# A change to a kernel

A Trainium2 kernel in raw Bass. Each change is traced through the code before it is run; then its result is given, and at the end why.

## The inputs

From the reference program:

~~~python
D_MODEL = 1024
BATCH = 1
SEQ = 512
DEPTH = 1
GMLP_WIDTH = 512
GMLP_GROUPS = 8
GMLP_HEAD = GMLP_WIDTH // GMLP_GROUPS
CHUNK = 128
S5_WIDTH = 256
S5_GROUP_CH = 16
S5_GROUPS = S5_WIDTH // S5_GROUP_CH
S5_STATE = 64
P_TOTAL = 2 * GMLP_WIDTH + S5_WIDTH + 2 * D_MODEL
N_EXPERTS = 16
CAPACITY_FACTOR = 2
EXPERT_FF = 2048
EPS = 1e-6
D_MIX = D_MODEL
D_LRU = D_MIX // 2
LRU_HEADS = 8
LRU_HEAD_DIM = D_LRU // LRU_HEADS
LRU_CONV = 4
LRU_C = 8.0
D_RET = D_MIX - D_LRU
RET_HEADS = 4
RET_HEAD_DIM = D_RET // RET_HEADS
RET_CHUNK = 128
ROPE_BASE = 10000.0
D_IN = 2 * D_LRU + 4 * D_RET
SPLITS = (D_LRU, 2 * D_LRU, 2 * D_LRU + D_RET, 2 * D_LRU + 2 * D_RET, 2 * D_LRU + 3 * D_RET)
D_FF = 3 * D_MODEL
FFN_CONV = 3
NORM_EPS = 1e-6
_drawn_inputs = setup_inputs
def setup_inputs(seed=0):
    out = dict(first_inputs(seed))
    for name, value in second_inputs(seed + 1).items():
        if name != "x":
            out[name + "_2"] = value
    return out
def setup_inputs(seed=0):
    import zlib
    import numpy as np
    out = dict(_drawn_inputs(seed))
    spreads = {}
    factors = {'b_gate': 5.367,
     'gmlp_ln_g': 4.205,
     'gmlp_ln_b': 3.741,
     's5_lam_re': 64.0,
     's5_b_re': 2.79,
     's5_b_im': 2.812,
     's5_c_im': 2.756,
     's5_b_glu': 8.0,
     'norm2_g': 2.862,
     'lru_gate_a_b_2': 29.639,
     'lru_gate_x_b_2': 8.0,
     'ret_norm_gain_2': 3.051,
     'ffn_conv_b_2': 4.537,
     'lru_norm_gain_2': 2.677}
    for name, (base, spread) in spreads.items():
        noise = np.random.default_rng([zlib.crc32(name.encode()), seed]).standard_normal(out[name].shape)
        drawn = base * np.exp(spread * noise) if base else spread * noise
        out[name] = __import__('jax').numpy.asarray(drawn.astype(out[name].dtype))
    for name, factor in factors.items():
        out[name] = (out[name] * factor).astype(out[name].dtype)
    return out
~~~

## The kernel

This version passes the check below. Parts that the changes do not touch are left out, as marked.

~~~python
import math
from contextlib import ExitStack
import concourse.bass as bass
import concourse.mybir as mybir
import numpy as np
from concourse.alu_op_type import AluOpType as ALU
F32 = mybir.dt.float32
F32R = mybir.dt.float32r
U32 = mybir.dt.uint32
ACT = mybir.ActivationFunctionType
AX = mybir.AxisListType
P = 128
SEQ, D = 512, 1024
NT, KD = SEQ // P, D // P
EPS = 1e-6
GW, NG = 512, 8
SW, SG, SH, SP_ = 256, 16, 16, 64
BL = 8
NB = SEQ // BL
NE, CAP, FF = 16, 64, 2048
LW, RH, HD, FF2 = 512, 4, 128, 3072
# ... lines 22 to 31 left out
C_ID, C_Q, C_ONE, C_I16, C_TOK, C_IOTA, C_MSK = 0, 128, 192, 320, 336, 340, 852
NPRM = 370
P_BG, P_GLU, P_LRE, P_LIM, P_DT, P_SD = 48, 64, 66, 82, 98, 114
P_LCV, P_LGB, P_LAM, P_LG, P_RG, P_FF = 130, 150, 158, 162, 166, 170
P_GX = 362
NSMALL, NCONST = 340, 1876
# ... lines 38 to 85 left out
    more = {
        "small": small, "s5b": s5b, "s5c": s5c,
        "x_t": i["x"][0].T.reshape(KD, P, SEQ).transpose(1, 0, 2),
        "gmlp_ws_t": i["gmlp_w_s"][0].transpose(2, 0, 1),
        "gmlp_bs": np.repeat(bs.transpose(1, 0, 2), 64, axis=0),
        "gmlp_ln": np.concatenate([i["gmlp_ln_g"], i["gmlp_ln_b"]]),
# ... lines 92 to 96 left out
        self.eng, self.sem, self.n, self.base = eng, sem, 0, None
# ... lines 98 to 127 left out
def ffn_up_chunk(w, col, h):
    return w["ffn_up_w_2"][512 * h:512 * h + 512, bass.ds(col, 512)] \
        .rearrange("(k p) n -> p k n", p=P), 4, 512
def ffn_down_chunk(w, row, h):
    return w["ffn_down_w_2"][bass.ds(row, 512), 512 * h:512 * h + 512].rearrange("(k p) n -> p k n", p=P), 4, 512
def build(nc, w, out):
    ctx = ExitStack()
    with ctx:
        BASE = 16512
        def at(name, shape, dt, off):
            return nc.alloc_sbuf_tensor_at(name, shape, dt, offset=BASE + int(off * 1024))
        sems, chains = {}, {}
        def sem(name):
            if name not in sems:
                sems[name] = ctx.enter_context(nc.semaphore(name))
            return sems[name]
# ... lines 144 to 147 left out
        xh = at("xh", [P, KD, SEQ], F32R, 64)
        xl = at("xl", [P, KD, SEQ], F32R, 80)
        cst = at("cst", [P, NSMALL], F32, 96)
        prm = at("prm", [P, NPRM], F32, 97.5)
        gains = prm[:, 0:P_BG].rearrange("p (n k) -> p n k", n=6)
        sm = at("sm", [P, 640], F32, 99)
        B = 102
        xt = at("xt", [P, KD, SEQ], F32, B + 89)
        xin = at("xin", [P, KD, SEQ], F32, B)
        sq = at("sq", [P, KD, SEQ], F32, B + 44)
        rb = at("rb", [P, SEQ], F32, B + 34)
# ... lines 159 to 199 left out
        htk = at("htk", [P, NT, D], F32, B + 73)
        wr = at("wr", [P, KD, NE], F32, B + 32)
# ... lines 202 to 208 stand in the diff
        lg = at("lg", [P, NT, NE], F32, B + 44)
        st = at("st", [P, 4, NT], F32, B + 44.25)
        rtk = st[:, 3, :]
# ... lines 212 to 228 left out
        kr = at("kr", [P, RH, SEQ], F32, B)
        v2 = at("v2", [P, NT, RH * HD], F32, B + 8)
# ... lines 231 to 240 stand in the diff
        qs = at("qs", [P, RH, SEQ], F32, B + 40)
        lx = at("lx", [P, 4, SEQ], F32, B + 48)
        aA = at("aA", [P, 4, SEQ], F32, B + 48)
        ml = at("ml", [P, 4, SEQ], F32R, B + 48)
        xc = at("xc", [P, 4, SEQ], F32, B + 56)
        mh = at("mh", [P, 4, SEQ], F32R, B + 56)
# ... lines 247 to 257 left out
        r4 = at("r4", [P, SEQ], F32, B + 64)
        sq2 = at("sq2", [P, KD, SEQ], F32, B + 66)
# ... lines 260 to 266 stand in the diff
        PP, QQ = 0, 4
        ident = cst[:, C_ID:C_ID + P]
        eps = sm[:, 0:1]
        ones = cst[:, C_ONE:C_ONE + P]
        first = weight_chunks(w)
        NFIRST = len(first)
        NEXP = NFIRST
        NX = 12 * NE
        second = second_chunks(w)
        NFFN = NEXP + len(second)
# ... lines 277 to 288 left out
        def num(n, i, per=1, add=0):
            return n // per + add if i is None else i[0] * (i[1] // per) + (n // per + add)
# ... lines 291 to 298 left out
        def load_chunk(sp, n, i=None, chunk=None):
            src, nk, nn = chunk or chunks[n]
            if n >= NEXP + NRAW:
                sp.wait_ge(sem("lo_done"), num(n, i, 1, 1 - NRAW))
            elif 2 <= n < NFIRST:
                sp.wait_ge(sem("lo_done"), n - 1)
            sp.dma_start(raw[:, raw_slot(n), 0:nk * nn].rearrange("p (k n) -> p k n", k=nk), src) \
                .then_inc(sem(f"raw_in{raw_slot(n)}"), 16)
# ... lines 307 to 312 left out
        def make_hi(act, n, i=None, size=CH):
            if i is None and n in chunks:
                size = chunks[n][1] * chunks[n][2]
            slot, used = ring(n)
            arrived(act, n, i)
            if used > 0:
                act.wait_ge(sem("pe_used"), num(used, i))
            act.activation(hi[slot][:, 0:size], raw[:, raw_slot(n), 0:size], ACT.Copy).then_inc(sem("hi_done"), 1)
        def make_lo(dve, n, i=None, size=CH):
            if i is None and n in chunks:
                size = chunks[n][1] * chunks[n][2]
            slot, used = ring(n)
            dve.wait_ge(sem("hi_done"), num(n, i, 1, 1))
            if used > 0:
                dve.wait_ge(sem("pe_used"), num(used, i))
            dve.tensor_tensor(lo[slot][:, 0:size], raw[:, raw_slot(n), 0:size], hi[slot][:, 0:size].bitcast(F32),
                              ALU.subtract).then_inc(sem("lo_done"), 1)
        def dense(pe, bank, n0, ktiles, ah, al, token_major, nn=512, i=None, between=None):
# ... lines 331 to 356 left out
                mm.then_inc(sem("pe_used"), 1)
                n += 1
        def chunk_mms(pe, n, bank, k0, nk, ah, al, token_major=False, opens=True, closes=True, by_tile=None, each=None,
                      after={}):
            slot = ring(n)[0]
            def one(part, m, kk):
                wt = (hi, lo)[part][slot]
                k = k0 + kk
                if token_major:
                    wv = wt[:, kk * 512:(kk + 1) * 512]
                    ops = [(t[:, k, m * P:(m + 1) * P], wv) for t in ((ah, al), (ah,))[part]]
                else:
                    wv = wt[:, kk * 512 + m * P:kk * 512 + (m + 1) * P]
                    ops = [(wv, t[:, k, :]) for t in ((ah, al), (ah,))[part]]
                for q, (l, r) in enumerate(ops):
                    mm = pe.matmul(ps[:, bank + m, :], l, r, start=(opens and kk == 0 and part == 0 and q == 0),
                                   stop=(closes and part == 1 and kk == nk - 1))
                return mm
            pe.wait_ge(sem("hi_done"), n + 1)
            if by_tile:
                pe.wait_ge(sem("lo_done"), n + 1)
                for kk in range(nk):
                    pe.wait_ge(sem(by_tile[0]), by_tile[1] + kk)
# ... lines 380 to 385 stand in the diff
                    for part in range(2):
                        for kk in range(nk):
                            mm = one(part, m, kk)
                    if m < 3:
                        mm.then_inc(sem(each), 1)
                    if m in after:
                        after[m]()
            else:
                for part in range(2):
                    if part == 1:
                        pe.wait_ge(sem("lo_done"), n + 1)
                    for m in range(4):
                        for kk in range(nk):
                            mm = one(part, m, kk)
                        if (part, m) in after:
                            after[part, m]()
            mm.then_inc(sem("pe_used"), 1)
        def squares(i):
            return (sq, rb) if i < 2 else (sq2, r4)
        def norm_squares(act, i, x, ready, tiles=range(KD)):
            for k in tiles:
# ... lines 407 to 419 stand in the diff
            act.activation(squares(i)[1][:], ps[:, bank, :], ACT.Sqrt, scale=1.0 / D, bias=eps) \
                .then_inc(sem("nrm_rms"), 1)
        def norm_scale(dve, ch, i, x):
            r = squares(i)[1]
            dve.wait_ge(sem("nrm_rms"), NTH[i])
# ... lines 425 to 429 left out
        GB, UB, YB, TB = 0, 2, 4, 5
# ... lines 431 to 455 left out
        def first_pe(pe):
# ... lines 457 to 483 left out
            for k in range(KD):
                pe.wait_ge(sem("xl_done"), k + 1)
                for m in range(4):
# ... lines 487 to 489 left out
                    pe.matmul(o, ah, wh, start=(k == 0), stop=False)
# ... lines 491 to 503 stand in the diff
            pe.wait_ge(sem("sblkg_done"), 1)
# ... lines 505 to 578 left out
        def first_act(act, a):
# ... lines 580 to 587 left out
            a(TY[:, 9, :], TY[:, 3, :], ACT.Exp, scale=8.0).then_inc(sem("exp_done"), 1)
            a(TY[:, 10, :], TY[:, 6, :], ACT.Sin).then_inc(sem("exp_done"), 1)
# ... lines 590 to 599 stand in the diff
            make_hi(act, 3)
            act.wait_ge(sem("pe_used"), 3)
            for t in range(NT):
                a(vg[:, t, :], ps[:, QQ + t, :], ACT.Gelu, scale=rtok[:, t:t + 1]).then_inc(sem("qq_taken"), 1)
# ... lines 604 to 680 left out
        def first_dve(dve, L):
            tt, ts, stt = dve.tensor_tensor, dve.tensor_scalar, dve.scalar_tensor_tensor
            def cmul(o, x, y, t, conj=False, minus=False):
# ... lines 684 to 688 left out
                if minus:
                    L(stt(o[1], o[1], -1.0, t[1], ALU.mult, ALU.subtract))
# ... lines 691 to 696 stand in the diff
# ... lines 697 to 708 left out
                    .then_inc(sem("xl_done"), 1)
# ... lines 710 to 753 left out
            def outputs(q):
# ... lines 755 to 757 left out
                cmul([CL[:, r, gs] for r in range(2)],
                     [PT[:, r, gs].unsqueeze(3).to_broadcast([P, GQ, 9, SH]) for r in range(2)],
# ... lines 760 to 772 stand in the diff
# ... lines 773 to 868 left out
                dve.wait_ge(sem("pe_used"), 14 + 2 * h)
# ... lines 870 to 872 left out
                dve.wait_ge(sem("pe_used"), 15 + 2 * h)
# ... lines 874 to 893 left out
            dve.wait_ge(sem("pe_used"), 19)
# ... lines 895 to 902 left out
                    dve.wait_ge(sem("pe_used"), NFIRST)
                tt(xt[:, 4 + m, :], xt[:, 4 + m, :], ps[:, QQ + m, :], ALU.add).then_inc(sem("x1_done"), 1)
        LB, SB, HB, IB = 0, 1, (2, 3), 4
        def routing_pe(pe):
            def turned(t, half):
                if half or t >= 2:
                    pe.wait_ge(sem("hth_done"), 4 * half + t - 1)
                for k in range(4):
# ... lines 911 to 925 stand in the diff
# ... lines 926 to 934 left out
            chunk_mms(pe, 20, QQ, 4, 4, xh, xl, opens=False, each="x4_ps",
                      after={0: first_logits, 1: lambda: logits(4), 2: lambda: logits(5)})
# ... lines 937 to 949 stand in the diff
# ... lines 950 to 1039 left out
        def experts_act(act, a):
# ... lines 1041 to 1043 left out
            def square(k):
                act.wait_ge(sem("x1_done"), k + 1)
                a(sqx[:, k, :], xt[:, k, :], ACT.Square).then_inc(sem("nrm_sq"), 1)
# ... lines 1047 to 1049 left out
                take_turned(t, 0)
# ... lines 1051 to 1061 stand in the diff
                take_turned(t, 1)
            def take_xe(q, turn):
                act.wait_ge(sem("gx_ps"), turn)
                for k in (2 * q, 2 * q + 1):
                    last = a(xe[:, k, :], ps[:, TB + q % 2, (k % 2) * P:(k % 2 + 1) * P], ACT.Copy,
                             scale=prm[:, P_GX + k:P_GX + k + 1])
# ... lines 1068 to 1072 left out
            def pair(i, last=False):
                for u in range(2):
# ... lines 1075 to 1090 left out
                    for h in range(2):
                        o = 64 * h
                        a(yy[64 * u:64 * u + 64, 512 * h:512 * h + 512], ps[o:o + 64, YB, :], ACT.Copy,
                          scale=cur[o:o + 64, u, 1:2]).then_inc(sem("yy_done"), 1)
# ... lines 1095 to 1098 left out
        def experts_dve(dve, L):
            tt, ts = dve.tensor_tensor, dve.tensor_scalar
            dve.sem_inc(sem("sc_taken"), KD + 1)
# ... lines 1102 to 1113 stand in the diff
            L(dve.tensor_reduce(st[:, 1, :], lg[:], AX.X, ALU.add))
            L(dve.reciprocal(st[:, 2, :], st[:, 1, :]))
            tt(lg[:], lg[:], st[:, 2, :].unsqueeze(2).to_broadcast([P, NT, NE]), ALU.mult).then_inc(sem("pr_done"), 1)
# ... lines 1117 to 1120 left out
            for r in range(CAP // 8):
                src, dst = sc[r % 2], sc[(r + 1) % 2]
# ... lines 1123 to 1153 left out
            def take_scattered(m, turn):
                dve.wait_ge(sem("sc_ps"), turn)
                tt(xt[:, m, :], xt[:, m, :], ps[:, TB + m % 3, :], ALU.add).then_inc(sem("sc_taken"), 1)
            final, first2 = gains[:, 2, :], gains[:, 3, :]
# ... lines 1158 to 1168 stand in the diff
                if not last:
# ... lines 1170 to 1202 left out
                        .then_inc(sem("xl_done"), 1)
        N2, SCS = NEXP, 1 + KD * (NE // 2 + 1)
        def squared(j, k):
            return sqs[:, k, :] if j == 0 else sqt[k // 6][:, k % 6, :]
        def second_pe(pe):
            chunk_mms(pe, N2, PP, 0, 4, xh, xl, closes=False, by_tile=("xl_done", KD + 1))
            pe.wait_ge(sem("yy_done"), 4 * (NE // 2) + 1)
# ... lines 1210 to 1230 stand in the diff
                for m in range(4):
                    mm = pe.matmul(ps[:, (PP, QQ)[r] + m, :], bd[:, r, m, :], xc[:, m, :], start=True, stop=True)
# ... lines 1233 to 1260 left out
            def lru_sum():
                pe.wait_ge(sem("o_done"), 3)
# ... lines 1263 to 1280 stand in the diff
            pe.wait_ge(sem("rot_done"), 2)
            scores(0)
            chunk_mms(pe, N2 + 9, PP, 4, 4, xh, xl, opens=False,
                      after={(0, 1): second_scores, (0, 3): second_values})
# ... lines 1285 to 1294 stand in the diff
            chunk_mms(pe, N2 + 14, PP, 4, 4, xh, xl, opens=False)
            chunk_mms(pe, N2 + 15, QQ, 4, 4, xh, xl, opens=False)
# ... lines 1297 to 1307 stand in the diff
                dense(pe, PP, n, KD, xh, xl, False, i=i)
# ... lines 1309 to 1346 left out
        def second_act(act, a):
            for m in range(KD):
                act.wait_ge(sem("sc_taken"), SCS - KD + m + 1)
                a(xh[:, m, :], xt[:, m, :], ACT.Copy, scale=gxx[:, m:m + 1]).then_inc(sem("xh_done"), 1)
                for j, g in enumerate((None, gss)):
                    a(squared(j, m), xt[:, m, :], ACT.Square, scale=1.0 if g is None else g[:, m:m + 1]) \
                        .then_inc(sem("nrm_sq"), 1)
            make_hi(act, N2 + 2)
            act.wait_ge(sem("lam_step"), 1)
# ... lines 1356 to 1378 stand in the diff
            for r, dst in enumerate((rA, iA)):
# ... lines 1380 to 1401 left out
            act.wait_ge(sem("pe_used"), N2 + 6)
# ... lines 1403 to 1405 left out
            act.wait_ge(sem("pe_used"), N2 + 8)
# ... lines 1407 to 1417 left out
            take_o(2)
# ... lines 1419 to 1433 stand in the diff
            for h in range(RH):
# ... lines 1435 to 1443 left out
            def new_tiles(tiles):
                for m in tiles:
                    act.wait_ge(sem("x3_done"), m + 1)
                    a(xh[:, m, :], xt[:, m, :], ACT.Copy, scale=gains[:, 4, m:m + 1]).then_inc(sem("xh_done"), 1)
                    a(sq2[:, m, :], xt[:, m, :], ACT.Square).then_inc(sem("nrm_sq"), 1)
            act.wait_ge(sem("pe_used"), N2 + 15)
            new_tiles(range(4))
# ... lines 1451 to 1465 stand in the diff
                    if b == 0 and down:
                        act.wait_ge(sem("act_lo"), lin(j, i, 1, 0))
                    for m in range(4):
# ... lines 1469 to 1480 stand in the diff
                    make_hi(act, n + 6, i)
                act.wait_ge(sem("prod_done"), lin(j, i, 1, 1))
                a(aH[p][:], ca[:], ACT.Copy).then_inc(sem("act_hi"), 1)
# ... lines 1484 to 1492 left out
        def second_dve(dve, L):
# ... lines 1494 to 1509 left out
            L(tt(lz(9), lz(9), lz(7), ALU.mult))
# ... lines 1511 to 1522 stand in the diff
            tt(rot[:], rot[:], by_token(r12, 2), ALU.mult).then_inc(sem("rotr_done"), 1)
            dve.wait_ge(sem("conv_step"), 2)
            for tap in range(1, 4):
# ... lines 1526 to 1529 left out
                if tap < 3:
# ... lines 1531 to 1537 stand in the diff
            dve.wait_ge(sem("v2_done"), NT)
            heads = v2[:].rearrange("p t (h e) -> p (t h) e", h=RH)
            L(dve.tensor_reduce(vmean, heads, AX.X, ALU.add))
            L(ts(vmean, vmean, 1.0 / HD, None, ALU.mult))
            tt(heads, heads, vmean.unsqueeze(2).to_broadcast([P, 16, HD]), ALU.subtract).then_inc(sem("vc_done"), 1)
            make_lo(dve, N2 + 5)
            dve.wait_ge(sem("lgate_done"), 8)
            dve.wait_ge(sem("conv_step"), 3)
# ... lines 1546 to 1567 left out
            dve.wait_ge(sem("pe_used"), N2 + 6)
# ... lines 1569 to 1572 left out
            dve.wait_ge(sem("pe_used"), N2 + 8)
# ... lines 1574 to 1578 left out
            def decay(h):
# ... lines 1580 to 1585 left out
# ... lines 1586 to 1591 stand in the diff
            decay(2)
            dve.wait_ge(sem("lru_step"), 5)
# ... lines 1594 to 1604 stand in the diff
            dve.wait_ge(sem("rv_ps"), 1)
            for h in range(RH):
                stt(qr[:, h, :], qr[:, h, :], prm[:, P_RG + h:P_RG + h + 1], ps[:, h, :], ALU.mult, ALU.mult) \
                    .then_inc(sem("yn_done"), 1)
            for m in range(4):
                dve.wait_ge(sem("mix_hi"), m + 1)
                tt(ml[:, m, :], rA[:, m, :], mh[:, m, :].bitcast(F32), ALU.subtract).then_inc(sem("mix_lo"), 1)
            dve.wait_ge(sem("pe_used"), N2 + 12)
            for h in range(RH):
                tt(gr[:, h, :], ps[:, QQ + h, :], r12[:], ALU.mult).then_inc(sem("gs_done"), 1)
# ... lines 1615 to 1623 left out
                        .then_inc(sem("mix_lo"), 1)
# ... lines 1625 to 1638 left out
                        .then_inc(sem("xl_done"), 1)
            dve.wait_ge(sem("x2_done"), 1)
            dve.wait_ge(sem("pe_used"), N2 + 15)
            add(PP, 0, "x3_done", True)
            new_rest(range(4))
            make_lo(dve, NFFN + 1)
# ... lines 1645 to 1672 stand in the diff
                        if tap == 2:
                            dve.wait_ge(sem("ftap_one"), lin(j, i, 2, b + 1))
                        for m in range(4):
                            last = stt(dst[:, m, tap:], fy[b][:, m, 0:SEQ - tap], fp[:, p, b, m, 2 - tap:3 - tap],
                                       dst[:, m, tap:], ALU.mult, ALU.add)
# ... lines 1678 to 1684 stand in the diff
                tt(ca[:], ca[:], cv[:], ALU.mult).then_inc(sem("prod_done"), 1)
                if down:
                    make_lo(dve, n + 6, i)
                    if adds:
                        dve.wait_ge(sem("pe_used"), num(n, i, 1, 5))
# ... lines 1690 to 1696 left out
                        dve.wait_ge(sem("pe_used"), num(n, i, 1, 6))
# ... lines 1698 to 1704 left out
            dve.wait_ge(sem("pe_used"), NFFN + 35)
# ... lines 1706 to 1710 left out
                    dve.wait_ge(sem("pe_used"), NFFN + 36)
# ... lines 1712 to 1714 left out
        def second_loads(sp):
# ... lines 1716 to 1730 left out
            def part(n, i, j):
                for b in range(2):
                    for h in range(2):
# ... lines 1734 to 1742 stand in the diff
            part(NFFN + 28, None, (NJ - 1, 0))
# ... lines 1744 to 1804 left out
            sp.wait_ge(sem("pe_used"), 17)
# ... lines 1806 to 1812 left out
            sp.wait_ge(sem("pe_used"), NFIRST)
# ... lines 1814 to 1861 left out
~~~

## The check

Each version is built for the chip and then run in the instruction-level simulator with its race detector on. The run must end, and the outputs must be finite and agree with the reference within bounds. A version can fail by a data race, a semaphore race, a deadlock, NaN or inf, wrong values, a read of memory that it has not written, or a refusal by the build. The simulator fills memory that was never written with NaN and refuses most reads of bytes that still belong to an earlier tile.

## Change 1, to the kernel above

~~~diff
--- before.py
+++ after.py
@@ -202,7 +202,7 @@
         wrg = at("wrg", [P, KD, 32], F32, B + 32.5)
         s1 = at("s1", [P, NT, P], F32, B + 34)
         sqx = at("sqx", [P, KD, SEQ], F32, B + 57)
-        part = [at(f"part{j}", [P, SEQ], F32, B + 51 + 2 * j) for j in range(2)]
+        part = at("part", [P, P], F32, B + 51)
         cst2 = at("cst2", [P, NCONST - NSMALL], F32, B + 38)
         iota = cst2[:, C_IOTA - NSMALL:C_IOTA - NSMALL + SEQ]
         msk = cst2[0:NE, C_MSK - NSMALL:C_MSK - NSMALL + NE * CAP]
@@ -231,10 +231,10 @@
         gl = at("gl", [P, 4, SEQ], F32, B + 16)
         rl = at("rl", [P, SEQ], F32, B + 16)
         r12 = at("r12", [P, SEQ], F32, B + 24)
-        rr = at("rr", [P, SEQ], F32, B + 26)
+        rr = at("rr", [P, 256], F32, B + 26)
         r1 = at("r1", [P, SEQ], F32, B + 28)
         sw = [at(f"sw{j}", [P, 1280], F32, B + (40, 26)[j]) for j in range(2)]
-        rv = at("rv", [P, SEQ], F32, B + 45)
+        sel = at("sel", [P, RH, P], F32, B + 46)
         sqs = at("sqs", [P, KD, SEQ], F32, B + 57)
         sqt = [at(f"sqt{j}", [P, 6 - 4 * j, SEQ], F32, (B + 32, B + 51)[j]) for j in range(2)]
         qr = at("qr", [P, RH, SEQ], F32, B + 32)
@@ -260,7 +260,9 @@
         fp = at("fp", [P, 2, 2, 4, 4], F32, B + 88)
         gxx, gss, rtok = sm[:, 8:16], sm[:, 16:24], sm[:, 24:28]
         vmean = sm[:, 32:48]
+        hot = sm[:, 150:198]
         pick = sm[:, 256:384]
+        rs = [sm[:, 384 + 128 * j:512 + 128 * j] for j in range(2)]
         def lz(j):
             return sm[:, 200 + 4 * j:204 + 4 * j]
         ps = ctx.enter_context(nc.psum_tensor("ps", [P, 8, 512], F32))
@@ -380,6 +382,8 @@
                     for part in range(2):
                         for m in range(4):
                             mm = one(part, m, kk)
+                    if kk in after:
+                        after[kk]()
             elif each:
                 pe.wait_ge(sem("lo_done"), n + 1)
                 for m in range(4):
@@ -407,13 +411,31 @@
                 name, value = ready(k)
                 act.wait_ge(sem(name), value)
                 act.activation(squares(i)[0][:, k, :], x[:, k, :], ACT.Square).then_inc(sem("nrm_sq"), 1)
-        NSQ, NTH = {0: 0, 1: KD, 4: 4 * KD, 5: 5 * KD}, {0: 1, 1: 2, 4: 4, 5: 5}
+        NSQ, NTH = {0: 0, 1: KD, 4: 4 * KD, 5: 5 * KD}, {0: 1, 4: 3, 5: 4}
         def norm_sums(pe, i, bank, tiles=range(KD)):
             for k in tiles:
                 pe.wait_ge(sem("nrm_sq"), NSQ[i] + k + 1)
                 mm = pe.matmul(ps[:, bank, :], ones, squares(i)[0][:, k, :], start=(k == 0), stop=(k == KD - 1))
                 if k == KD - 1:
                     mm.then_inc(sem("nrm_ps"), 1)
+        def strip_sums(pe, i, bank):
+            for k in range(KD):
+                pe.wait_ge(sem("nrm_sq"), NSQ[i] + k + 1)
+                for t in range(NT):
+                    mm = pe.matmul(strip(bank, t), ones[:, 0:32], squares(i)[0][:, k, t * P:(t + 1) * P],
+                                   start=(k == 0), stop=(k == KD - 1))
+            mm.then_inc(sem("nrm_ps"), 1)
+        def strip(bank, t, c=0):
+            return ps[32 * t:32 * t + 32, bank, c:c + P]
+        def strip_spread(pe, r, bank, c):
+            for t in range(NT):
+                mm = pe.matmul(ps[:, bank + t, c:c + P], pick[32 * t:32 * t + 32], r[32 * t:32 * t + 32],
+                               start=True, stop=True)
+            return mm
+        def strip_root(act, i, bank):
+            act.wait_ge(sem("nrm_ps"), NTH[i])
+            act.wait_ge(sem("eps_done"), 1)
+            act.activation(rs[0], ps[:, bank, 0:P], ACT.Sqrt, scale=1.0 / D, bias=eps).then_inc(sem("nrm_rms"), 1)
         def norm_root(act, i, bank):
             act.wait_ge(sem("nrm_ps"), NTH[i])
             act.wait_ge(sem("eps_done"), 1)
@@ -491,13 +513,13 @@
                     pe.matmul(o, al, wh, start=False, stop=False)
                     mm = pe.matmul(o, ah, wl, start=False, stop=(k == KD - 1))
             mm.then_inc(sem("pe_used"), 1)
-            norm_sums(pe, 0, QQ + 3)
+            strip_sums(pe, 0, QQ + 3)
+            def spread_first():
+                pe.wait_ge(sem("rb_done"), 1)
+                strip_spread(pe, rs[0], PP, SW)
+                pe.transpose(ps[:, PP, SW + P:SW + 2 * P], rs[0], ident).then_inc(sem("rt_ps"), 1)
             chunk_mms(pe, 1, QQ, 0, 4, xh, xl, True, closes=False,
-                      after={(0, 2): lambda: pe.wait_ge(sem("nrm_rms"), 1)})
-            pe.wait_ge(sem("rb_done"), 1)
-            for t in range(NT):
-                mm = pe.matmul(ps[:, PP, SW + t:SW + t + 1], rb[:, t * P:(t + 1) * P], ident[:, 0:1], start=True, stop=True)
-            mm.then_inc(sem("rt_ps"), 1)
+                      after={(0, 1): spread_first, (0, 2): lambda: pe.wait_ge(sem("nrm_rms"), 1)})
             chunk_mms(pe, 2, QQ, 4, 4, xh, xl, True, opens=False)
             tables(0)
             chunk_mms(pe, 3, QQ, 0, 4, xh, xl, closes=False, after=taken_up_to(pe, 0))
@@ -590,10 +612,11 @@
             a(TY[:, 11, :], TY[:, 7, :], ACT.Sin).then_inc(sem("exp_done"), 1)
             norm_squares(act, 0, xin, lambda k: (f"x_in{k // 2}", 16))
             make_hi(act, 1)
-            norm_root(act, 0, QQ + 3)
+            strip_root(act, 0, QQ + 3)
             make_hi(act, 2)
             act.wait_ge(sem("rt_ps"), 1)
-            a(rtok, ps[:, PP, SW:SW + NT], ACT.Copy).then_inc(sem("rt_done"), 1)
+            a(rtok, ps[:, PP, SW + P:SW + 2 * P:32], ACT.Copy).then_inc(sem("rt_done"), 1)
+            a(rb[:].rearrange("p (t c) -> p t c", t=NT), ps[:, PP:PP + NT, SW:SW + P], ACT.Copy).then_inc(sem("spr_out"), 1)
             act.wait_ge(sem("rt_done"), 1)
             for t in range(NT):
                 a(stok[:, t, :], ps[:, PP + t, 0:SW], ACT.Copy, scale=rtok[:, t:t + 1]).then_inc(sem("s_tok"), 1)
@@ -691,6 +714,11 @@
                 else:
                     L(tt(o[1], o[1], t[1], ALU.subtract if conj else ALU.add))
             dve.memset(eps, EPS).then_inc(sem("eps_done"), 1)
+            dve.memset(pick, 0.0)
+            L(dve.memset(hot, 0.0))
+            for h in range(4):
+                dve.memset(pick[32 * h:32 * h + 1], 1.0)
+            dve.memset(hot[:, 16:17], 1.0)
             dve.wait_ge(sem("cst_in"), 32)
             y = lambda i: prm[:, P_LRE + SG * i:P_LRE + SG * i + SG] if i < 2 else TY[:, i, :]
             dve.wait_ge(sem("dt_done"), 1)
@@ -760,13 +788,13 @@
                      [ct[:, r, gs].unsqueeze(2).to_broadcast([P, GQ, 9, SH]) for r in range(2)], tm, minus=True)
                 dve.sem_inc(sem("tab_q"), 1)
             def take(dst, n):
+                dve.wait_ge(sem("spr_out"), 1)
                 dve.wait_ge(sem("pe_used"), n)
                 for m in range(4):
                     tt(dst[:, m, :], ps[:, QQ + m, :], rb[:], ALU.mult).then_inc(sem("qq_taken"), 1)
             inputs(0)
             dve.wait_ge(sem("nrm_rms"), 1)
-            L(dve.reciprocal(rb[:], rb[:]))
-            dve.sem_inc(sem("rb_done"), 1)
+            dve.reciprocal(rs[0], rs[0]).then_inc(sem("rb_done"), 1)
             make_lo(dve, 2)
             outputs(0)
             inputs(1)
@@ -911,15 +939,14 @@
                     mm = pe.transpose(ps[:, HB[t % 2], k * P:(k + 1) * P], xt[:, 4 * half + k, t * P:(t + 1) * P], ident)
                 mm.then_inc(sem("hT_ps"), 1)
             def logits(k):
-                o = slice(32 * (k % 4), 32 * (k % 4) + 32)
                 pe.wait_ge(sem("x1_done"), k + 1)
-                mm = pe.matmul(ps[o, LB, :], wrg[:, k, :], xt[:, k, :], start=(k < 4), stop=(k >= 4))
+                for t in range(NT):
+                    pe.matmul(strip(LB, t), wrg[:, k, :], xt[:, k, t * P:(t + 1) * P], start=(k == 0), stop=False)
+                pe.wait_ge(sem("nrm_sq"), KD + k + 1)
+                for t in range(NT):
+                    mm = pe.matmul(strip(LB, t), hot[:, 0:32], sqx[:, k, t * P:(t + 1) * P], start=False, stop=(k == KD - 1))
                 if k == KD - 1:
                     mm.then_inc(sem("lg_ps"), 1)
-                pe.wait_ge(sem("nrm_sq"), KD + k + 1)
-                mm = pe.matmul(ps[o, SB, :], ones[:, 0:32], sqx[:, k, :], start=(k < 4), stop=(k >= 4))
-                if k == KD - 1:
-                    mm.then_inc(sem("nrm_ps"), 1)
             def first_turned():
                 pe.wait_ge(sem("x1_done"), 4)
                 turned(0, 0)
@@ -937,13 +964,8 @@
             logits(6)
             logits(7)
             pe.wait_ge(sem("part_done"), 1)
-            for t in range(NT):
-                pe.matmul(ps[:, LB, t * NE:(t + 1) * NE], part[0][:, t * P:(t + 1) * P], cst[:, C_Q:C_Q + NE],
-                          start=True, stop=True)
-            pe.wait_ge(sem("part_done"), 2)
-            for t in range(NT):
-                mm = pe.matmul(ps[:, SB, t:t + 1], part[1][:, t * P:(t + 1) * P],
-                               cst[:, C_Q + NE:C_Q + NE + 1], start=True, stop=True)
+            for bank in (SB, LB):
+                mm = pe.transpose(ps[:, bank, 0:P], part[:], ident)
             mm.then_inc(sem("lg_ps"), 1)
             for t in range(NT):
                 turned(t, 1)
@@ -1051,11 +1073,8 @@
             make_hi(act, 20)
             for k in range(4, KD):
                 square(k)
-            act.wait_ge(sem("nrm_ps"), 2)
-            act.wait_ge(sem("part_done"), 1)
-            a(part[1][:], ps[:, SB, :], ACT.Copy).then_inc(sem("part_done"), 1)
             act.wait_ge(sem("lg_ps"), 2)
-            a(rtk, ps[:, SB, 0:NT], ACT.Sqrt, scale=1.0 / D, bias=eps).then_inc(sem("nrm_rms"), 1)
+            a(rtk, ps[:, LB, NE:P:32], ACT.Sqrt, scale=1.0 / D, bias=eps).then_inc(sem("rt_done"), 1)
             act.wait_ge(sem("lgm_done"), 1)
             a(lg[:], lg[:], ACT.Exp).then_inc(sem("lge_done"), 1)
             for t in range(NT):
@@ -1102,12 +1121,12 @@
             for name in ("yy_done", "t1_done"):
                 dve.sem_inc(sem(name), 1)
             dve.wait_ge(sem("lg_ps"), 1)
-            dve.tensor_copy(part[0][:], ps[:, LB, :]).then_inc(sem("part_done"), 1)
+            dve.tensor_copy(part[:], ps[:, LB, 0:P]).then_inc(sem("part_done"), 1)
             dve.wait_ge(sem("lg_ps"), 2)
-            raw_lg = ps[:, LB, 0:NT * NE].rearrange("p (t e) -> p t e", t=NT)
+            raw_lg = ps[:, SB, 0:P].rearrange("p (t e) -> p t e", t=NT)[:, :, 0:NE]
             L(dve.tensor_reduce(st[:, 0, :], raw_lg, AX.X, ALU.max))
             L(tt(lg[:], raw_lg, st[:, 0, :].unsqueeze(2).to_broadcast([P, NT, NE]), ALU.subtract))
-            dve.wait_ge(sem("nrm_rms"), 2)
+            dve.wait_ge(sem("rt_done"), 2)
             L(dve.reciprocal(rtk, rtk))
             tt(lg[:], lg[:], rtk.unsqueeze(2).to_broadcast([P, NT, NE]), ALU.mult).then_inc(sem("lgm_done"), 1)
             dve.wait_ge(sem("lge_done"), 1)
@@ -1158,11 +1177,8 @@
             tt(gxx, final, first2, ALU.mult)
             L(tt(gss, final, final, ALU.mult))
             ts(gss, gss, EPS, None, ALU.add).then_inc(sem("gss_done"), 1)
-            dve.memset(pick, 0.0)
             L(dve.memset(sm[:, 2:3], EPS))
             dve.memset(sm[64:P, 2:3], EPS * EPS)
-            for h in range(RH):
-                dve.memset(pick[32 * h:32 * h + 1], 1.0)
             def pair(i, first=False, last=False):
                 if first:
                     dve.wait_ge(sem("idm_done"), 3)
@@ -1210,21 +1226,25 @@
             for k in range(KD):
                 for j in range(2):
                     pe.wait_ge(sem("nrm_sq"), 2 * KD + 2 * k + j + 1)
-                    mm = pe.matmul(ps[64 * j:64 * j + 64, YB, :], ones[:, 0:64], squared(j, k),
-                                   start=(k == 0), stop=(k == KD - 1))
+                    for half in range(2):
+                        q = 2 * j + half
+                        mm = pe.matmul(ps[32 * q:32 * q + 32, YB, 0:256], ones[:, 0:32],
+                                       squared(j, k)[:, 256 * half:256 * half + 256], start=(k == 0), stop=(k == KD - 1))
             mm.then_inc(sem("nrm_ps"), 1)
-            chunk_mms(pe, N2 + 1, PP, 4, 4, xh, xl, opens=False, by_tile=("xl_done", KD + 5))
-            pe.wait_ge(sem("nrm_rms"), 3)
+            def spread_two():
+                pe.wait_ge(sem("rms_step"), 1)
+                for q in range(4):
+                    pe.matmul(ps[:, QQ + q, 256:512], pick[32 * q:32 * q + 32], rr[32 * q:32 * q + 32], start=True, stop=True)
+                for b in range(2):
+                    mm = pe.transpose(ps[:, QQ + 1, b * P:(b + 1) * P], rr[:, b * P:(b + 1) * P], ident)
+                mm.then_inc(sem("rt_ps"), 1)
+            chunk_mms(pe, N2 + 1, PP, 4, 4, xh, xl, opens=False, by_tile=("xl_done", KD + 5), after={1: spread_two})
+            pe.wait_ge(sem("rms_step"), 3)
+            pe.wait_ge(sem("rt_done"), 3)
             chunk_mms(pe, N2 + 2, QQ, 0, 4, xh, xl, True, closes=False)
-            pe.wait_ge(sem("rms_step"), 3)
-            pe.wait_ge(sem("conv_step"), 1)
-            for t in range(NT):
-                mm = pe.matmul(ps[:, PP, t:t + 1], r12[:, t * P:(t + 1) * P], ident[:, 0:1], start=True, stop=True)
-            mm.then_inc(sem("rt_ps"), 1)
             chunk_mms(pe, N2 + 3, QQ, 4, 4, xh, xl, True, opens=False)
             pe.wait_ge(sem("conv_step"), 3)
             pe.wait_ge(sem("bd_in"), 64)
-            pe.wait_ge(sem("rt_done"), 2)
             for r in range(2):
                 if r:
                     pe.wait_ge(sem("v2_done"), NT)
@@ -1263,18 +1283,28 @@
                 values(3)
                 for m in range(4):
                     pe.wait_ge(sem("lsq_done"), m + 1)
-                    mm = pe.matmul(ps[:, 0, :], ones, xc[:, m, :], start=(m == 0), stop=(m == 3))
+                    for t in range(NT):
+                        mm = pe.matmul(strip(0, t), ones[:, 0:32], xc[:, m, t * P:(t + 1) * P], start=(m == 0), stop=(m == 3))
                 mm.then_inc(sem("lsum_ps"), 1)
             def head_vars():
                 for h in range(RH):
                     pe.wait_ge(sem("csq_done"), h + 1)
-                    mm = pe.matmul(ps[32 * h:32 * h + 32, 1, :], ones[:, 0:32], kr[:, h, :], start=True, stop=True)
+                    for t in range(NT):
+                        mm = pe.matmul(strip(1, t, P), hot[:, 16 - h:48 - h], kr[:, h, t * P:(t + 1) * P],
+                                       start=(h == 0), stop=(h == RH - 1))
                 mm.then_inc(sem("hvar_ps"), 1)
-            def spread():
+            def spread_lru():
+                pe.wait_ge(sem("rb_done"), 2)
+                pe.wait_ge(sem("hstd_done"), 1)
+                strip_spread(pe, rs[0], 0, 2 * P).then_inc(sem("rt_ps"), 1)
+            def spread_heads():
                 pe.wait_ge(sem("rv_done"), 1)
-                pe.wait_ge(sem("lrms_done"), 1)
-                for h in range(RH):
-                    mm = pe.matmul(ps[:, h, :], pick[32 * h:32 * h + 32], rv[32 * h:32 * h + 32], start=True, stop=True)
+                pe.wait_ge(sem("spr_out"), 2)
+                for d in range(4):
+                    for t in range(NT):
+                        h = (t + d) % RH
+                        mm = pe.matmul(ps[:, h, t * P:(t + 1) * P], sel[32 * t:32 * t + 32, h, :], rs[1][32 * t:32 * t + 32],
+                                       start=True, stop=True)
                 mm.then_inc(sem("rv_ps"), 1)
             pe.wait_ge(sem("rot_done"), 1)
             chunk_mms(pe, N2 + 8, PP, 0, 4, xh, xl, closes=False)
@@ -1285,10 +1315,10 @@
             pe.wait_ge(sem("o_done"), 2)
             chunk_mms(pe, N2 + 10, QQ, 0, 4, xh, xl, closes=False,
                       after={(0, 1): third_scores, (0, 3): fourth_scores, (1, 3): lru_sum})
-            chunk_mms(pe, N2 + 11, QQ, 4, 4, xh, xl, opens=False, after={(0, 0): head_vars, (0, 3): spread})
-            pe.wait_ge(sem("mix_lo"), 4)
+            chunk_mms(pe, N2 + 11, QQ, 4, 4, xh, xl, opens=False,
+                      after={(0, 0): head_vars, (0, 1): spread_lru, (0, 3): spread_heads})
             pe.wait_ge(sem("yn_done"), RH)
-            chunk_mms(pe, N2 + 12, PP, 0, 4, mh, ml, closes=False)
+            chunk_mms(pe, N2 + 12, PP, 0, 4, mh, ml, closes=False, by_tile=("mix_lo", 1))
             pe.wait_ge(sem("gs_done"), 5)
             chunk_mms(pe, N2 + 13, QQ, 0, 4, mh, ml, closes=False)
             pe.wait_ge(sem("mix_lo"), KD)
@@ -1297,11 +1327,14 @@
             pe.wait_ge(sem("x3_done"), 4)
             chunk_mms(pe, NFFN, PP, 0, 4, xh, xl, closes=False, by_tile=("xl_done", 2 * KD + 1))
             pe.wait_ge(sem("x3_done"), KD)
-            norm_sums(pe, 4, QQ + 3)
-            chunk_mms(pe, NFFN + 1, QQ, 0, 4, xh, xl, closes=False,
-                      after={(0, 2): lambda: pe.wait_ge(sem("nrm_rms"), 4)})
-            chunk_mms(pe, NFFN + 2, PP, 4, 4, xh, xl, opens=False, by_tile=("xl_done", 2 * KD + 5))
-            chunk_mms(pe, NFFN + 3, QQ, 4, 4, xh, xl, opens=False)
+            strip_sums(pe, 4, QQ + 3)
+            def spread_fourth():
+                pe.wait_ge(sem("rb_done"), 3)
+                strip_spread(pe, rs[0], QQ, P).then_inc(sem("rt_ps"), 1)
+            chunk_mms(pe, NFFN + 1, PP, 4, 4, xh, xl, opens=False, by_tile=("xl_done", 2 * KD + 5), after={1: spread_fourth})
+            pe.wait_ge(sem("spr_out"), 3)
+            for h in range(2):
+                chunk_mms(pe, NFFN + 2 + h, QQ, 4 * h, 4, xh, xl, opens=(h == 0), closes=(h == 1))
             def part(n, i, j):
                 pe.wait_ge(sem("fy_done"), lin(j, i, 2, -1))
                 pe.wait_ge(sem("dn_taken"), lin(j, i, 2, -1))
@@ -1356,23 +1389,22 @@
             a(lz(1), lz(0), ACT.Exp, scale=-1.0).then_inc(sem("lam_step"), 1)
             act.wait_ge(sem("lam_step"), 3)
             a(lz(3), lz(2), ACT.Ln).then_inc(sem("lam_step"), 1)
-            act.wait_ge(sem("nrm_ps"), 3)
-            a(rr[:], ps[:, YB, :], ACT.Sqrt, scale=1.0 / D, bias=sm[:, 2:3]).then_inc(sem("nrm_rms"), 1)
+            act.wait_ge(sem("nrm_ps"), 2)
+            a(rr[:], ps[:, YB, 0:256], ACT.Sqrt, scale=1.0 / D, bias=sm[:, 2:3]).then_inc(sem("nrm_rms"), 1)
             make_hi(act, N2 + 3)
-            act.wait_ge(sem("rms_step"), 1)
-            for o in (0, 64):
-                a(r12[o:o + 64], rr[64:P], ACT.Copy).then_inc(sem("rms_step"), 1)
-            for o in (0, 64):
-                a(r1[o:o + 64], rr[0:64], ACT.Copy).then_inc(sem("rms_step"), 1)
+            act.wait_ge(sem("rt_ps"), 2)
+            for j, dst in ((2, r12), (0, r1)):
+                a(dst[:].rearrange("p (b c) -> p b c", b=2), ps[:, QQ + j:QQ + j + 2, 256:512], ACT.Copy) \
+                    .then_inc(sem("rms_step"), 1)
+            a(rtok.rearrange("p (h b) -> p h b", h=2),
+              ps[:, QQ + 1, 0:256].rearrange("p (b c) -> p c b", b=2)[:, 64:P:32, :], ACT.Copy).then_inc(sem("rt_done"), 1)
             make_hi(act, N2 + 4)
             act.wait_ge(sem("conv_step"), 1)
             for m in range(4):
                 c = P_LCV + 5 * m
                 last = a(xc[:, m, :], lx[:, m, :], ACT.Identity, scale=prm[:, c + 3:c + 4], bias=prm[:, c + 4:c + 5])
             last.then_inc(sem("conv_step"), 1)
-            act.wait_ge(sem("rt_ps"), 2)
-            a(rtok, ps[:, PP, 0:NT], ACT.Copy).then_inc(sem("rt_done"), 1)
-            act.wait_ge(sem("rt_done"), 2)
+            act.wait_ge(sem("rt_done"), 3)
             act.wait_ge(sem("pe_used"), N2 + 4)
             for t in range(NT):
                 a(v2[:, t, :], ps[:, QQ + t, :], ACT.Copy, scale=rtok[:, t:t + 1]).then_inc(sem("v2_done"), 1)
@@ -1419,15 +1451,17 @@
             act.wait_ge(sem("hy_done"), 1)
             for m in range(4):
                 a(xc[:, m, :], rA[:, m, :], ACT.Square).then_inc(sem("lsq_done"), 1)
+            make_hi(act, N2 + 12)
             take_o(3)
             for h in range(RH):
                 act.wait_ge(sem("o_done"), h + 1)
                 a(kr[:, h, :], qr[:, h, :], ACT.Square).then_inc(sem("csq_done"), 1)
             act.wait_ge(sem("lsum_ps"), 1)
-            a(rl[:], ps[:, 0, :], ACT.Sqrt, scale=1.0 / LW, bias=eps).then_inc(sem("lrms_done"), 1)
+            a(rs[0], ps[:, 0, 0:P], ACT.Sqrt, scale=1.0 / LW, bias=eps).then_inc(sem("lrms_done"), 1)
             act.wait_ge(sem("hvar_ps"), 1)
-            a(rv[:], ps[:, 1, :], ACT.Sqrt, scale=1.0 / HD, bias=eps).then_inc(sem("hstd_done"), 1)
-            make_hi(act, N2 + 12)
+            a(rs[1], ps[:, 1, P:2 * P], ACT.Sqrt, scale=1.0 / HD, bias=eps).then_inc(sem("hstd_done"), 1)
+            act.wait_ge(sem("rt_ps"), 3)
+            a(rl[:].rearrange("p (t c) -> p t c", t=NT), ps[:, 0:NT, 2 * P:3 * P], ACT.Copy).then_inc(sem("spr_out"), 1)
             for m in range(4):
                 act.wait_ge(sem("mix_done"), m + 1)
                 a(mh[:, m, :], rA[:, m, :], ACT.Copy).then_inc(sem("mix_hi"), 1)
@@ -1451,15 +1485,12 @@
             make_hi(act, NFFN + 1)
             act.wait_ge(sem("pe_used"), N2 + 16)
             new_tiles(range(4, KD))
-            make_hi(act, NFFN + 2)
-            norm_root(act, 4, QQ + 3)
+            strip_root(act, 4, QQ + 3)
+            act.wait_ge(sem("rt_ps"), 4)
+            a(r4[:].rearrange("p (t c) -> p t c", t=NT), ps[:, QQ:QQ + NT, P:2 * P], ACT.Copy).then_inc(sem("spr_out"), 1)
             def part(n, i, j, down=True):
                 p = j[0] % 2
-                if down:
-                    make_hi(act, n + 2, i)
-                else:
-                    make_hi(act, n + 3)
-                    make_hi(act, n + 4)
+                make_hi(act, n + 2, i)
                 act.wait_ge(sem("par_done"), lin(j, i, 1, 1))
                 for b in range(2):
                     act.wait_ge(sem("fy_done"), lin(j, i, 2, b + 1))
@@ -1469,12 +1500,9 @@
                         last = a((ca, cv)[b][:, m, :], fy[b][:, m, :], ACT.Identity,
                                  scale=fp[:, p, b, m, 2:3], bias=fp[:, p, b, m, 3:4])
                     last.then_inc(sem("ftap_done"), 1)
-                    if down:
-                        make_hi(act, n + 3 + 2 * b, i)
-                        if b == 0:
-                            make_hi(act, n + 4, i)
-                    elif b == 1:
-                        make_hi(act, n + 5)
+                    make_hi(act, n + 3 + 2 * b, i)
+                    if b == 0:
+                        make_hi(act, n + 4, i)
                 act.wait_ge(sem("fa_done"), lin(j, i, 1, 1))
                 a(ca[:], ca[:], ACT.Gelu_apprx_tanh).then_inc(sem("gelu_done"), 1)
                 if down:
@@ -1511,12 +1539,12 @@
             L(tt(lz(9), lz(9), lz(6), ALU.add))
             ts(lz(4), lz(9), 8.0, None, ALU.mult)
             ts(lz(5), lz(9), -8.0, None, ALU.mult).then_inc(sem("lam_step"), 1)
-            dve.wait_ge(sem("nrm_rms"), 3)
+            dve.wait_ge(sem("nrm_rms"), 2)
             dve.reciprocal(rr[:], rr[:]).then_inc(sem("rms_step"), 1)
             make_lo(dve, N2 + 3)
             def by_token(v, n):
                 return v[:].unsqueeze(1).to_broadcast([P, n, SEQ])
-            dve.wait_ge(sem("rms_step"), 3)
+            dve.wait_ge(sem("rms_step"), 2)
             dve.wait_ge(sem("pe_used"), N2 + 2)
             tt(lx[:], ps[:, PP:PP + 4, :], by_token(r12, 4), ALU.mult).then_inc(sem("conv_step"), 1)
             dve.wait_ge(sem("tab_in"), 16)
@@ -1531,7 +1559,7 @@
                     L(last)
             last.then_inc(sem("conv_step"), 1)
             make_lo(dve, N2 + 4)
-            dve.wait_ge(sem("rms_step"), 5)
+            dve.wait_ge(sem("rms_step"), 3)
             for k in range(KD):
                 last = stt(xt[:, k, :], xt[:, k, :], gains[:, 2, k:k + 1], r1[:], ALU.mult, ALU.mult)
             last.then_inc(sem("x2_done"), 1)
@@ -1586,6 +1614,7 @@
                 last.then_inc(sem("dec_done"), 1)
             decay(0)
             decay(1)
+            dve.tensor_copy(sel[:], cst[:, C_Q:C_Q + RH].unsqueeze(2).to_broadcast([P, RH, P]))
             dve.wait_ge(sem("pe_used"), N2 + 10)
             tt(gl[:], ps[:, PP:PP + 4, :], by_token(r12, 4), ALU.mult).then_inc(sem("gs_done"), 1)
             make_lo(dve, N2 + 11)
@@ -1594,11 +1623,12 @@
             dve.wait_ge(sem("gl_done"), 1)
             tt(rA[:], rA[:], gl[:], ALU.mult).then_inc(sem("hy_done"), 1)
             decay(3)
+            make_lo(dve, N2 + 12)
             dve.wait_ge(sem("lrms_done"), 1)
-            L(dve.reciprocal(rl[:], rl[:]))
+            dve.reciprocal(rs[0], rs[0]).then_inc(sem("rb_done"), 1)
             dve.wait_ge(sem("hstd_done"), 1)
-            dve.reciprocal(rv[:], rv[:]).then_inc(sem("rv_done"), 1)
-            make_lo(dve, N2 + 12)
+            dve.reciprocal(rs[1], rs[1]).then_inc(sem("rv_done"), 1)
+            dve.wait_ge(sem("spr_out"), 2)
             for m in range(4):
                 stt(rA[:, m, :], rA[:, m, :], prm[:, P_LG + m:P_LG + m + 1], rl[:], ALU.mult, ALU.mult) \
                     .then_inc(sem("mix_done"), 1)
@@ -1645,28 +1675,21 @@
             dve.wait_ge(sem("pe_used"), N2 + 16)
             add(QQ, 1, "x3_done", True)
             new_rest(range(4, KD))
-            make_lo(dve, NFFN + 2)
-            dve.wait_ge(sem("nrm_rms"), 4)
-            L(dve.reciprocal(r4[:], r4[:]))
+            dve.wait_ge(sem("nrm_rms"), 3)
+            dve.reciprocal(rs[0], rs[0]).then_inc(sem("rb_done"), 1)
             for h in range(2):
                 dve.sem_inc(sem("dn_taken"), 1)
             def part(n, i, j, down=True, adds=True):
                 p = j[0] % 2
                 dve.tensor_copy(fp[:, p].rearrange("p a b c -> p (a b c)"), prm[:, bass.ds(lin(j, i, 32, P_FF), 32)]) \
                     .then_inc(sem("par_done"), 1)
-                if down:
-                    make_lo(dve, n + 2, i)
-                else:
-                    make_lo(dve, n + 3)
-                    make_lo(dve, n + 4)
+                make_lo(dve, n + 2, i)
                 for b in range(2):
                     dst = (ca, cv)[b]
-                    dve.wait_ge(sem("pe_used"), num(n, i, 1, 2 + 2 * b) if down else n + 3 + b)
+                    dve.wait_ge(sem("spr_out"), 3)
+                    dve.wait_ge(sem("pe_used"), num(n, i, 1, 2 + 2 * b))
                     tt(fy[b][:], ps[:, (PP, QQ)[b]:(PP, QQ)[b] + 4, :], by_token(r4, 4), ALU.mult).then_inc(sem("fy_done"), 1)
-                    if down:
-                        make_lo(dve, n + 3 + 2 * b, i)
-                    elif b == 1:
-                        make_lo(dve, n + 5)
+                    make_lo(dve, n + 3 + 2 * b, i)
                     dve.wait_ge(sem("par_done"), lin(j, i, 1, 1))
                     dve.wait_ge(sem("ftap_done"), lin(j, i, 2, b + 1))
                     for tap in range(1, 3):
@@ -1678,7 +1701,7 @@
                         if tap == 1:
                             last.then_inc(sem("ftap_one"), 1)
                     last.then_inc(sem(("fa_done", "fv_done")[b]), 1)
-                    if b == 0 and down:
+                    if b == 0:
                         make_lo(dve, n + 4, i)
                 dve.wait_ge(sem("gelu_done"), lin(j, i, 1, 1))
                 dve.wait_ge(sem("fv_done"), lin(j, i, 1, 1))
@@ -1734,9 +1757,9 @@
                         load_chunk(sp, n + 2 * b + h, i, ffn_up_chunk(w, lin(j, i, 512, FF2 * b), h))
                 for h in range(2):
                     load_chunk(sp, n + 4 + h, i, ffn_down_chunk(w, lin(j, i, 512, -512), h))
-            for h in range(2):
-                for b in range(2):
-                    load_chunk(sp, NFFN + 2 * h + b, None, ffn_up_chunk(w, FF2 * b, h))
+            for b in range(2):
+                for h in range(2):
+                    load_chunk(sp, NFFN + 2 * b + h, None, ffn_up_chunk(w, FF2 * b, h))
             with sp.Fori(0, NJ // 2 - 1) as i:
                 for u in range(2):
                     part(NFFN + 4 + 6 * u, (i, 12), (1 + u, 2))
~~~

### Trace

1. Hunks in order.
- Buffers: `part` becomes one [P,P] at B+51; `rr` shrinks to 256 columns; `rv` goes; `sel` is 2 KiB at B+46; `hot` is sm 150:198, `rs` sm 384:640.
- `by_tile` gains `after[kk]`; `NTH` loses key 1 and is renumbered; `strip_*` helpers appear.
- First norm: strips in bank 7, spread into banks 0-3 columns 256:384, transpose into bank 0 columns 384:512; new `spr_out`.
- `pick` and `hot` are set up at the start of `first_dve`.
- Routing: logits and squares share bank LB; transposes go to SB and LB; `rtk` signals `rt_done`.
- Second norm: four quadrants of YB, spread into banks 4-7 columns 256:512, transposes into bank 5.
- LRU and head norms: strips in banks 0 and 1, spreads in 0-3; chunk N2+12 goes by tile; `make_hi` and `make_lo` of N2+12 move earlier.
- FFN start: chunk order, loads and `part` are regularised; `r4` comes through `spr_out` 3.

2. Counters. `nrm_ps` and `nrm_rms` were raised at five places. Routing no longer raises them, so first, second, fourth and fifth give 1, 2, 3, 4: `{0: 1, 4: 3, 5: 4}` and the literal 2s agree. `rt_done`: first 1, routing 2, second 3; the waits read 1, 2, 3. `rt_ps` is 1, 2, 3, 4 and `spr_out` 1, 2, 3. `rms_step` is 1 (Vector), 2 and 3 (Scalar, behind `rt_ps` 2, which follows PE's wait for 1), so `r12` at 2 and `r1` at 3 are right.

3. `pick` and `hot`. Is a row's 1.0 lost to the zero memset? `L(dve.memset(hot, 0.0))` stands between the zeros and the ones; the ones precede `rb_done` on the same queue. Slices `16-h:48-h` run from 13:45 to 16:48, inside 48 columns, and put column 16 at output row h. sm 150:198 misses lz (200:240), and `rs` ends at 640, the width of `sm`. Uses of `sm` in omitted lines cannot be examined.

4. First norm. `strip_sums` opens each quadrant of bank 7 at k=0. PE in chunk 1, after m=1, waits `rb_done` 1. Can that cycle? Scalar issues `make_hi(1)` and then `strip_root`, whose `nrm_ps` comes from PE before the chunk; Vector follows on `nrm_rms`. No edge returns to the rest of chunk 1. m=3 overwrites bank 7 only after `nrm_rms` 1. The spreads land at 256:384 beside finished sums in 0:256; `start` clears bits, not data, as the Trainium skill's PSUM page states. The transposed columns 384, 416, 448 and 480 are tokens' strips 0 to 3, so `rtok` is right. `take` now waits `spr_out` 1 before reading `rb`.

5. Routing. For each k, four strips get wrg and then `hot[:, 0:32]`; row 32t+16 gains the squares. This needs wrg column 16 to be zero; the fill is left out. The last matmul, k=7 and t=3, raises `lg_ps` 1; Vector copies bank 0 into `part`, PE transposes it to SB and then LB, and raises 2. Vector reads bank 1 (32t+0..15) while Scalar reads bank 0 at 16, 48, 80, 112: different banks, hence no collision. `lgm_done` comes after `rt_done` 2, so both reads precede what follows it.

6. Second norm. Quadrant q=2j+half holds 256 tokens; bias rows 0:64 and 64:128 still match j. Spread q=0,1 gives `r1` and q=2,3 gives `r12`. Bank 5's transpose, c=64 or 96 and b=0 or 1, puts t=2h+b in `rtok`. Could Vector still be reading banks 5 and 6 for the scatter when kk=1 is done? `spread_two` waits `rms_step` 1, which needs all squares, and those need every `sc_taken`. Bank 4 was read before `nrm_rms` 2. QQ is reopened only after `rms_step` 3 and `rt_done` 3. The removed `conv_step` 1 wait protected PP; the next printed PP write waits `conv_step` 3. `make_hi(N2 + 3)` ahead of `rt_ps` needs no more of PE than chunk N2, already reachable.

7. `sel`. It covers B+46..48, which is qs[:, 3, :] (qs is B+40..48). Is qs still needed? `sw[0]` occupies B+40..45 and has 1280 columns, the size of a triangular score block (512+384+256+128). If `decay` fills it, as this size suggests, qs heads 0 to 2 are destroyed before the third scores, so qs would not be their operand. The bodies of `decay` and `scores` are left out; no printed line reads qs that late. The values: C_Q selected row e of each 32-row strip in the old logits, so sel[32t+r, h, :] is 1 where r=h. PE reads it after `rv_done`, a later Vector instruction.

8. LRU and heads. Bank 0 columns 0:128 become rs[0]; bank 1 columns 128:256 become rs[1]. `spread_lru` waits `rb_done` 2 and `hstd_done`, so both reads are over before it writes banks 0-3 at 256:384. `spread_heads` waits `spr_out` 2. Its banks run 0,1,2,3 then 1,2,3,0, and so on: neighbours always differ, though a different row tile reaches one bank again three or more matmuls later. The skill forbids simultaneous row tiles in a bank; it also has matmuls complete in program order with starts about 4 ns apart when tiles differ, so overlap on the chip cannot be ruled out there. The exposure is one to rank, not a certainty.

9. Moved N2+12 split. Scalar makes hi after the `lsq_done` squares; Vector makes lo after decay(3). Could the ring block? A three-slot ring needs chunk N2+9, a two-slot ring N2+10. The last chunk matmul of N2+10 precedes `lru_sum`, hence does not wait for `take_o(3)`. No cycle shows. N2+12 by tile waits `mix_lo` 1 to 4, each implying its `mix_hi`; `yn_done` 4 frees banks 0-3. `rl` at B+16 is written after `hy_done`, gl's last printed read.

10. FFN start. Loads are b0h0, b0h1, b1h0, b1h1; PE runs PP k0=0, PP k0=4, QQ k0=0, QQ k0=4, matching. `spread_fourth` writes banks 4-7 after `x3_done` 8 and `rb_done` 3; QQ waits `spr_out` 3. `part(NFFN)` makes hi and lo of n+2, then n+3 and n+4, then n+5; the Vector waits are NFFN+2 for PP and NFFN+4 for QQ, all produced earlier. The reused rs[0] is free because Scalar waited `rt_ps` 3.

11. Weighing. No printed line gives a certain failure. The riskiest new access is `sel` over qs with its row-tile reads: `rv_done` closes the read, while the overlap rests on omitted lines. Next are the bank rotation in `spread_heads`, hidden uses of `sm`, and wrg's padding. The forecast is that it passes.

Verdict before the run: it passes the check (chance of passing: 80 in 100).

### Result

The version failed with a data race.

~~~text
PsumBankConflict: PSUM bank conflict (core 0): PE WRITE(ps) and the earlier PE WRITE(ps) both use PSUM bank 1, partitions 0-31, and nothing orders them: the earlier instruction is PE instruction #4080 and engine PE is only synchronized with PE instructions through #4062. PSUM collision: two Tensor Engine matmuls from different row tiles (stationary operands at SBUF partitions 32 and 0, tiling mode 32x128) write the same PSUM bank quadrant (partitions 0-127 and 0-127) without ordering. The PE array runs different row tiles of one tiling mode concurrently; on trn2 this is NRT error 1004 (PSUM_COLLISION) at 4 or more fp32 columns per matmul and silently wrong sums at 1-2 columns.
Prior Instruction I-4003 :  PE Matmult out=[dt.float32@ps_set+640:[[4096, 128], [1, 128]]] in=[dt.float32@sm_60_set+20992:[[640, 32], [1, 128]], dt.float32@sel_153_set+16512:[[512, 32], [1, 128]]] start_tensor_calc=True stop_tensor_calc=True tile_size=(32, 128) tile_position=(32, 0) 
Current Instruction I-4006 :  PE Matmult out=[dt.float32@ps_set+512:[[4096, 128], [1, 128]]] in=[dt.float32@sm_60_set+512:[[640, 32], [1, 128]], dt.float32@sel_153_set+128:[[512, 32], [1, 128]]] start_tensor_calc=True stop_tensor_calc=True tile_size=(32, 128) tile_position=(0, 0) 
~~~

## Trying a fix

Step 8 found this: I-4003 is t=1, d=0 (row tile 32, bank 1); I-4006 is t=0, d=1 (row tile 0, same bank). Each round must complete before the next starts. Other printed spreads give each row tile its own bank.

~~~diff
--- before.py
+++ after.py
@@ -1302,9 +1302,11 @@
                 pe.wait_ge(sem("spr_out"), 2)
                 for d in range(4):
+                    if d:
+                        pe.wait_ge(sem("rv_ps"), d)
                     for t in range(NT):
                         h = (t + d) % RH
                         mm = pe.matmul(ps[:, h, t * P:(t + 1) * P], sel[32 * t:32 * t + 32, h, :], rs[1][32 * t:32 * t + 32],
                                        start=True, stop=True)
-                mm.then_inc(sem("rv_ps"), 1)
+                    mm.then_inc(sem("rv_ps"), 1)
             pe.wait_ge(sem("rot_done"), 1)
             chunk_mms(pe, N2 + 8, PP, 0, 4, xh, xl, closes=False)
@@ -1633,5 +1635,5 @@
                 stt(rA[:, m, :], rA[:, m, :], prm[:, P_LG + m:P_LG + m + 1], rl[:], ALU.mult, ALU.mult) \
                     .then_inc(sem("mix_done"), 1)
-            dve.wait_ge(sem("rv_ps"), 1)
+            dve.wait_ge(sem("rv_ps"), 4)
             for h in range(RH):
                 stt(qr[:, h, :], qr[:, h, :], prm[:, P_RG + h:P_RG + h + 1], ps[:, h, :], ALU.mult, ALU.mult) \
~~~

The last matmul of each round raises `rv_ps`, and matmuls complete in program order, so the wait for `d` orders all four banks before they meet another row tile. Inside a round the banks differ. Vector now waits for 4, so it starts after the last round. The new risk is a left-out wait on `rv_ps` that still reads 1. The overlap of `sel` with `qs` and the later FFN start, possibly not yet reached, weigh more. Chance of passing: 82 in 100.

The patched version passed the check.

The run confirms that the `rv_ps` waits remove the conflict and that no later fault was hidden; the patched version was not run on a chip. The patch cures the fault and gives up overlap between rounds. "Each round must complete" says too much: d=1, t=0 meets only bank 1, last written by d=0, t=1. A bank for each row tile, as in `strip_spread`, with the Vector read reordered, would need no waits between rounds.

## Why change 1 failed

Before the change, `spread` wrote `ps[:, h, :]` from row tile h alone, so each bank had one row tile.

A chip is exposed: the skill measured error 1004 at 4 or more fp32 columns, with 128 here. Whether a pair three matmuls apart really overlaps on a chip was not run.

The trace in hindsight. Step 8 met the fault and dropped it. It wrote "a different row tile reaches one bank again three or more matmuls later" and granted that overlap "cannot be ruled out", then called it "not a certainty". That let distance in the queue weigh against the hazard, where the check asks for a synchronisation. Between d=0 and d=1 the loop of the failing version prints no wait.

Step 11 then said "No printed line gives a certain failure" and ranked `sel` over qs first; both are wrong. The contrast was printed in `strip_spread`: `ps[:, bank + t, c:c + P]` keeps row tile t in bank `bank + t`.

Step 8's "neighbours always differ" is true, also where d changes: t=3 of one round and t=0 of the next hit banks 3 and 1, 0 and 2, 1 and 3. The error is only that neighbours are not the whole condition.

The `sel` placement, the uses of `sm` and the padding of `wrg` are unchanged in the patched version.

To carry over. When matmuls of one tiling mode take their operands from different row tiles, list the row tiles that write each PSUM bank and 32-partition quadrant across the whole loop. Two different ones with nothing but queue order between them are a fault, however many matmuls stand between.
